# A change to a kernel

A Trainium2 kernel in raw Bass. Each change is traced through the code before it is run; then its result is given, and at the end why.

## The inputs

From the reference program:

~~~python
D_MODEL = 1024
BATCH = 1
SEQ = 256
DEPTH = 1
DEC_BATCH = 8
DEC_SEQ = 8
PAST_LEN = 1024
PAGE_SIZE = 128
GLA_HEADS = 4
GLA_DK = D_MODEL // 2 // GLA_HEADS
GLA_DV = D_MODEL // GLA_HEADS
GLA_LOWRANK = 16
GLA_GATE_NORM = 16.0
GLA_CHUNK = 16
MOBA_HEADS = 8
MOBA_HD = 64
MOBA_BLOCK = 256
MOBA_TOPK = 3
MOBA_QCHUNK = 16
ROPE_THETA = 10000.0
N_EXPERTS = 32
TOP_K = 4
D_FF = D_MODEL
SWIGLU_LIMIT = 7.0
SWIGLU_ALPHA = 1.702
MOE_BLOCK = 128
EPS = 1e-6
GLA_KW = GLA_HEADS * GLA_DK
GLA_VW = GLA_HEADS * GLA_DV
MOBA_W = MOBA_HEADS * MOBA_HD
IN_SPLITS = (GLA_KW, GLA_KW, GLA_VW, GLA_VW, GLA_LOWRANK, MOBA_W, MOBA_W, MOBA_W, D_MODEL, D_MODEL)
IN_WIDTH = 2 * GLA_KW + 2 * GLA_VW + GLA_LOWRANK + 3 * MOBA_W + 2 * D_MODEL
kernel_name = 'hybrid_gla_moba_moe_decode_step'
_drawn_inputs = setup_inputs
def setup_inputs(seed: int = 0) -> dict:
    key = jax.random.key(seed)
    ks = jax.random.split(key, 32)
    n_pages = PAST_LEN // PAGE_SIZE
    n_used = DEC_BATCH * n_pages
    n_pool = n_used + (n_used + 3) // 4
    def nrm(k, shape, scale):
        return jax.random.normal(k, shape, jnp.float32) * scale
    D = D_MODEL
    return {
        'x_prompt': nrm(ks[0], (BATCH, SEQ, D), 1.0),
        'x_sample': nrm(ks[1], (DEC_BATCH, DEC_SEQ, D), 1.0),
        'cache_k': nrm(ks[2], (DEPTH, n_pool, PAGE_SIZE, MOBA_HEADS, MOBA_HD), 1.0),
        'cache_v': nrm(ks[3], (DEPTH, n_pool, PAGE_SIZE, MOBA_HEADS, MOBA_HD), 1.0),
        'state_gla': nrm(ks[4], (DEPTH, DEC_BATCH, GLA_HEADS, GLA_DK, GLA_DV), 1.0),
        'page_table': jax.random.permutation(ks[5], n_pool)[:n_used].reshape(DEC_BATCH, n_pages).astype(jnp.int32),
        'c_prompt': nrm(ks[6], (BATCH, D), 1.0),
        'c_sample': nrm(ks[7], (DEC_BATCH, D), 1.0),
        'w_ada': nrm(ks[8], (DEPTH, D, 6 * D), D ** -0.5),
        'b_ada': nrm(ks[9], (DEPTH, 6 * D), 0.01),
        'g_norm1': 1.0 + nrm(ks[10], (DEPTH, D), 0.02),
        'w_in': nrm(ks[11], (DEPTH, D, IN_WIDTH), D ** -0.5),
        'w_gla_a2': nrm(ks[12], (DEPTH, GLA_LOWRANK, GLA_KW), GLA_LOWRANK ** -0.5),
        'b_gla_a2': nrm(ks[13], (DEPTH, GLA_KW), 0.1),
        'g_gla_head': 1.0 + nrm(ks[14], (DEPTH, GLA_DV), 0.02),
        'w_proj_gla': nrm(ks[15], (DEPTH, GLA_VW, D), GLA_VW ** -0.5),
        'w_proj_moba': nrm(ks[16], (DEPTH, MOBA_W, D), MOBA_W ** -0.5),
        'w_out': nrm(ks[17], (DEPTH, D, D), D ** -0.5),
        'g_norm2': 1.0 + nrm(ks[18], (DEPTH, D), 0.02),
        'w_router': nrm(ks[19], (DEPTH, D, N_EXPERTS), D ** -0.5),
        'b_router': nrm(ks[20], (DEPTH, N_EXPERTS), 0.01),
        'w_gate_up': nrm(ks[21], (DEPTH, N_EXPERTS, D, 2 * D_FF), D ** -0.5),
        'b_gate_up': nrm(ks[22], (DEPTH, N_EXPERTS, 2 * D_FF), 0.01),
        'w_down': nrm(ks[23], (DEPTH, N_EXPERTS, D_FF, D), D_FF ** -0.5),
        'b_down': nrm(ks[24], (DEPTH, N_EXPERTS, D), 0.01),
        'g_final': 1.0 + nrm(ks[25], (D,), 0.02),
    }
def setup_inputs(seed=0):
    import zlib
    import numpy as np
    out = dict(_drawn_inputs(seed))
    spreads = {}
    factors = {'g_norm1': 2.721,
     'g_gla_head': 3.607,
     'b_gate_up': 38.225,
     'b_down': 55.177,
     'g_final': 7.639,
     'g_norm2': 3.526,
     'b_router': 6.247}
    for name, (base, spread) in spreads.items():
        noise = np.random.default_rng([zlib.crc32(name.encode()), seed]).standard_normal(out[name].shape)
        drawn = base * np.exp(spread * noise) if base else spread * noise
        out[name] = __import__('jax').numpy.asarray(drawn.astype(out[name].dtype))
    for name, factor in factors.items():
        out[name] = (out[name] * factor).astype(out[name].dtype)
    return out
~~~

## The kernel

This version passes the check below. Parts that the changes do not touch are left out, as marked.

~~~python
from contextlib import ExitStack
import concourse.bass as bass
from concourse import mybir
F32 = mybir.dt.float32
I32 = mybir.dt.int32
U32 = mybir.dt.uint32
ACT = mybir.ActivationFunctionType
ALU = mybir.AluOpType
AX = mybir.AxisListType.X
P = 128
D = 1024
KD = D // P
NP_TOK, NB, LS = 256, 8, 8
NS_TOK = NB * LS
T = NP_TOK + NS_TOK
TILES = ((0, 128), (128, 128), (256, 64))
GH, DK, DV = 4, 128, 256
CH = 16
MH, HD = 8, 64
# ... lines 20 to 25 left out
LEVELS = (16, 32, 64)
CLAMP = 38.0 * GATE_NORM
EPS = 1e-6
NE, TOPK = 32, 4
BT = 64
# ... lines 31 to 37 stand in the diff
SLOT = 4096
RING = 6
PRE = 4
NMEM = 28248
# ... lines 42 to 45 left out
for _name, _n in (("ident", 128), ("ones", 128), ("gla_p", 512), ("gla_s", 64), ("rows_s", 8),
                  ("causal", 384), ("own", 512), ("cos", 96), ("sin", 96), ("before", 128), ("iota", 64), ("stack", 32),
                  ("tri", 16), ("scan", 320), ("row0", 64), ("half", 1)):
# ... lines 49 to 51 left out
def constants():
# ... lines 53 to 65 left out
    col = np.arange(64)[None, :]
    for b in range(NB):
        c["own"][:, 64 * b:64 * b + 64] = np.where((col // LS == b) & (col % LS <= r % LS), 0, NEG)
    half = HD // 2
    inv = (np.float32(1.0) / (np.float32(10000.0) ** (np.arange(half, dtype=np.float32) / np.float32(half)))).astype(np.float32)
    for t, (t0, n) in enumerate(TILES):
# ... lines 72 to 86 left out
class Steps:
    def __init__(self, engine, sem):
        self.engine, self.sem, self.fixed, self.local, self.loop, self.per = engine, sem, 0, 0, None, 0
    def link(self, ins):
        ins.then_inc(self.sem, 1)
        self.local += 1
        done = self.fixed + self.local
        self.engine.wait_ge(self.sem, done if self.loop is None else self.loop * self.per + done)
    def enter(self, loop, per):
        self.fixed, self.local, self.loop, self.per = self.fixed + self.local, 0, loop, per
    def leave(self, times):
        assert self.local == self.per, (self.local, self.per)
        self.fixed, self.local, self.loop = self.fixed + times * self.per, 0, None
def decoder_layer(nc, x_prompt, x_sample, cache_k, cache_v, state_gla, page_table, c_prompt, c_sample,
                  w_ada, b_ada, g_norm1, w_in, w_gla_a2, b_gla_a2, g_gla_head, w_proj_gla, w_proj_moba,
                  w_out, g_norm2, w_router, b_router, w_gate_up, b_gate_up, w_down, b_down, g_final, consts,
                  y_prompt, y_sample, k_prompt, v_prompt, gla_prompt, k_sample, v_sample, gla_sample):
    with ExitStack() as ctx:
        def sb(name, shape, dt=F32):
            return ctx.enter_context(nc.sbuf_tensor(name, shape, dt))
# ... lines 107 to 113 stand in the diff
        def part(base, at, *dims):
            n = 1
            for d in dims:
                n *= d
            v = base[:, at:at + n]
            if len(dims) == 2:
                v = v.rearrange("p (a b) -> p a b", b=dims[1])
            if len(dims) == 3:
                v = v.rearrange("p (a b c) -> p a b c", b=dims[1], c=dims[2])
            return v
        cst = mem[:, 0:NCST]
        def const(name):
            a, n = CST[name]
            return mem[:, a:a + n]
# ... lines 128 to 176 left out
        colC = part(mem, small + 104, 16)
        colD = part(mem, small + 120, 16)
        eps = part(mem, small + 136, 1)
# ... lines 180 to 198 left out
        m0 = o + 10752
        bias = [part(mem, m0, 3072), part(mem, m0 + 3072, 3072)]
        x_in = [part(mem, m0 + 6144, D), part(mem, m0 + 7168, D)]
        xeT = [part(mem, m0 + 8192, KD, BT), part(mem, m0 + 8704, KD, BT)]
        glu = part(mem, m0 + 9216, 512)
        lin = part(mem, m0 + 9728, 512)
        sig = part(mem, m0 + 10240, 512)
        act_m = part(mem, m0 + 10752, 512)
        actT = part(mem, m0 + 11264, 4, 2, BT)
        y_out = [part(mem, m0 + 11776, 512), part(mem, m0 + 12288, 512)]
        r0 = o + 5120
# ... lines 210 to 219 left out
        col = part(mem, r0 + 912, 3, NE)
        lg_f = part(mem, r0 + 1772, T)
        rtmp = part(mem, m0 + 9216, 3, TOPK, NE)
        row_k = part(mem, m0 + 9600, 3 * TOPK)
        col_k = part(mem, m0 + 9612, 3 * TOPK)
        row_oh = part(mem, m0 + 9624, 3 * TOPK, BT)
        col_oh = part(mem, m0 + 10392, 3 * TOPK, NCOL)
        asgf = part(mem, r0 + 1136, 3 * TOPK)
        gates = part(mem, r0 + 1148, 3, TOPK)
        gsum = part(mem, r0 + 1160, 3)
        xcmp = part(mem, r0 + 1164, NX, NE)
        gate_p = part(mem, o + 2560, D)
        gate_s = part(mem, o + 3584, D)
# ... lines 233 to 248 stand in the diff
        land = [sem(f"land{i}") for i in range(RING)]
        slot_used = sem("slot_used")
        s0_used = sem("s0_used")
        cst_in, vec_in, c_in, x_in_s, wsm_in, pt_in = (sem(n) for n in ("cst_in", "vec_in", "c_in", "x_land", "wsm_in", "pt_in"))
        dve_step, act_step, eps_sb = sem("dve_step"), sem("act_step"), sem("eps_sb")
        vecT_ps, vecT_sb, c_exp, c_silu, cT_ps, cT_sb = (sem(n) for n in ("vecT_ps", "vecT_sb", "c_exp", "c_silu", "cT_ps", "cT_sb"))
        xT_ps, xT_sb, sq_sb, ss_ps = (sem(n) for n in ("xT_ps", "xT_sb", "sq_sb", "ss_ps"))
        ada_ps, mod_rows, modT_ps, mod_done = (sem(n) for n in ("ada_ps", "mod_rows", "modT_ps", "mod_done"))
        hp_sb, h_done, hs_done, rms_sb = sem("hp_sb"), sem("h_done"), sem("hs_done"), sem("rms_sb")
        fm_ps, fm_sb, gr_sb, tm_ps, tm_sb = (sem(n) for n in ("fm_ps", "fm_sb", "gr_sb", "tm_ps", "tm_sb"))
        gla_d, gla_a, q128_sb = sem("gla_d"), sem("gla_a"), sem("q128_sb")
        kt_ps, kt_sb, km_sb, qm_sb, att_ps, att_sb, d_ps, s_new, o_part = (
            sem(n) for n in ("kt_ps", "kt_sb", "km_sb", "qm_sb", "att_ps", "att_sb", "d_ps", "s_new", "o_part"))
        o_sq, o_norm, ot_ps, ot_sb = (sem(n) for n in ("o_sq", "o_norm", "ot_ps", "ot_sb"))
        ms_ps, ms_max, ms_exp, mt_ps, mt_sb, mo_ps, mo_sb, mot_ps, mot_sb = (
            sem(n) for n in ("ms_ps", "ms_max", "ms_exp", "mt_ps", "mt_sb", "mo_ps", "mo_sb", "mot_ps", "mot_sb"))
        q_sb, kt2_ps, kt2_sb, cs_ps, cs_max, cs_exp, cp_ps, cp_a, cp_d, co_ps, co_sb, cot_ps, cot_sb = (
            sem(n) for n in ("q_sb", "kt2_ps", "kt2_sb", "cs_ps", "cs_max", "cs_exp", "cp_ps", "cp_a", "cp_d",
                             "co_ps", "co_sb", "cot_ps", "cot_sb"))
        pj_ps, pj_sb, sq2_sb, ss2_ps, rt_ps, h2t_ps, h2t_sb, h2_out = (
            sem(n) for n in ("pj_ps", "pj_sb", "sq2_sb", "ss2_ps", "rt_ps", "h2t_ps", "h2t_sb", "h2_out"))
        asg_in, lgf_ps, lgf_sb, picked, rank_ps, hot_sb, slots_ps, g_max, g_exp, ix_done, route_done = (
            sem(n) for n in ("asg_in", "lgf_ps", "lgf_sb", "picked", "rank_ps", "hot_sb", "slots_ps", "g_max", "g_exp",
                             "ix_done", "route_done"))
# ... lines 273 to 284 stand in the diff
        N_GQ, N_GK, N_TM, N_GR = 4, 5, (6, 8, 10, 12, 14), (16, 18)
        N_S0, N_BA, N_CACHE, N_PROJ = 21, 23, 27, 43
        N_PRE = 48
        w_in2 = w_in[0]
# ... lines 289 to 313 left out
        for half in range(2):
# ... lines 315 to 321 left out
        def wait_item(eng, n):
            eng.wait_ge(land[n % PRE], landed[n])
# ... lines 324 to 327 left out
        def _(sp):
# ... lines 329 to 395 left out
            def expert_slot(e, s):
                if s < PRE:
                    sp.dma_start(ring[:, s, :].rearrange("p (k n) -> p k n", k=2),
                                 w_gate_up[0, bass.ds(e, 1), 2 * P * s:2 * P * (s + 1), :].rearrange("o (k p) n -> p (o k) n", p=P)).then_inc(land[s], 16)
                else:
                    k = s - PRE
                    sp.dma_start(ring[:, s, :].rearrange("p (k n) -> p k n", k=4),
                                 w_down[0, bass.ds(e, 1), 4 * P * k:4 * P * (k + 1), :].rearrange("o (k p) n -> p (o k) n", p=P)).then_inc(land[s], 16)
            def expert_bias(e, par):
                sp.dma_start(bias[par][0:1, 0:2 * D], b_gate_up[0, bass.ds(e, 1), :]).then_inc(b_land[par], 16)
                sp.dma_start(bias[par][0:1, 2 * D:3 * D], b_down[0, bass.ds(e, 1), :]).then_inc(b_land[par], 16)
# ... lines 407 to 410 left out
            sp.dma_start(gfin, g_final.rearrange("(o d) -> o d", o=1).to_broadcast([P, D])).then_inc(gfin_in, 16)
            for t, (t0, n) in enumerate(TILES):
                sp.wait_ge(h2t_sb, 2 * t + 2)
                sp.dma_start(h2_rows[t0:t0 + n, :], h2_tok[0:n, t, :]).then_inc(h2_out, 16)
# ... lines 415 to 418 left out
            sp.wait_ge(zero_sb, 2)
# ... lines 420 to 434 left out
            with sp.If(n_extra > 0):
                with sp.Fori(0, NX) as i:
                    with sp.If(i < n_extra):
                        e = sp.value_load(eid[0:1, bass.ds(i, 1)], min_val=0, max_val=NE - 1)
                        sp.wait_ge(slot_used, (i + NE) * RING)
                        expert_bias(e, 0)
# ... lines 441 to 455 stand in the diff
            sp.wait_ge(v_out, 32)
            sp.wait_ge(gs_out, 16)
            sp.wait_ge(s0_used, 32)
        @block.tensor
        def _(pe):
            mm = nc.tensor.matmul
            def tr(out, in_, n=P):
                return nc.tensor.transpose(out, in_, ident[0:n, 0:n])
            pe.wait_ge(cst_in, 16)
            pe.wait_ge(vec_in, 80)
            tr(ps[:, 0, 0:NVEC], vraw[0:NVEC, :], NVEC).then_inc(vecT_ps, 1)
# ... lines 467 to 642 left out
            def prompt_scores(h):
# ... lines 644 to 646 left out
                bank = 2 + h % 2
# ... lines 648 to 656 left out
            def prompt_values(h):
# ... lines 658 to 660 left out
                bank, hs = 6 + h % 2, slice(h * HD, (h + 1) * HD)
# ... lines 662 to 797 left out
            for tt in range(3):
                nn, cols = TILES[tt][1], slice(NE * (tt + 1), 4 * NE)
# ... lines 800 to 804 left out
            pe.wait_ge(gate_x_sb, 1)
            for i in range(10):
                pe.wait_ge(h2t_sb, i + 3)
                for q in range(4):
                    m, cols = 4 * (i % 2) + q, slice(q * P, (q + 1) * P)
                    if i < 2:
                        last = mm(ps[:, (6 + i) % 4, cols], modT[:, 5, m, 0:1].to_broadcast([P, P]), ident, start=True, stop=True)
                    elif i < 4:
                        last = mm(ps[0:NS_TOK, (6 + i) % 4, cols], gate_x[:, m, :], ident, start=True, stop=True)
                    else:
                        t0, n = TILES[(i - 4) // 2]
                        last = tr(ps[0:n, (6 + i) % 4, cols], xT[:, m, t0:t0 + n])
                last.then_inc(h2t_ps, 1)
# ... lines 818 to 835 stand in the diff
                for s in range(PRE):
                    pe.wait_ge(land[s], weights + land0[s])
# ... lines 838 to 870 stand in the diff
                with pe.Fori(0, NX) as i:
# ... lines 872 to 881 stand in the diff
            act.wait_ge(c_in, 32)
            a.activation(cexp[0:9, :], craw[0:9, :], ACT.Exp, scale=-1.0).then_inc(c_exp, 1)
            for k in range(KD):
                act.wait_ge(xT_ps, k + 1)
                a.copy(xT[:, k, :], ps[:, 2 + k % 3, 0:T]).then_inc(xT_sb, 1)
# ... lines 887 to 889 left out
            a.activation(rstd, ps[:, 5, 0:T], ACT.Sqrt, scale=1.0 / D, bias=eps).then_inc(rms_sb, 1)
            def shifted(shift, before):
                for k in range(KD):
                    act.wait_ge(hp_sb, before + k + 1)
                    a.activation(hT[:, k, 0:NP_TOK], hT[:, k, 0:NP_TOK], ACT.Identity, bias=modT[:, shift, k, 0:1]).then_inc(h_done, 1)
            shifted(0, 0)
            for n in range(13):
                act.wait_ge(fm_ps, n + 1)
                bank = ps[:, n % 3, 0:T]
                if n == 0:
                    a.copy(gaT[0:16, :], bank[0:16, :]).then_inc(fm_sb, 1)
                elif n < 5:
                    a.copy(gqT[:, n - 1, :], bank).then_inc(fm_sb, 1)
                elif n < 9:
                    a.copy(gkT[:, n - 5, :], bank).then_inc(fm_sb, 1)
                else:
                    h = n - 9
                    a.activation(elT[:, h, :], bank, ACT.Identity, bias=vT[:, V_BA2 + h:V_BA2 + h + 1]).then_inc(fm_sb, 1)
# ... lines 908 to 910 left out
            a.activation(eqT, eqT, ACT.Ln, bias=1.0).then_inc(gla_a, 1)
            act.wait_ge(gla_d, 3)
            a.activation(ekT, eqT, ACT.Exp, scale=-1.0 / GATE_NORM).then_inc(act_step, 1)
            act.wait_ge(act_step, 2)
            a.activation(eqT, eqT, ACT.Exp, scale=1.0 / GATE_NORM).then_inc(act_step, 1)
            a.activation(e0T, bT, ACT.Exp, scale=1.0 / GATE_NORM).then_inc(gla_a, 1)
            act.wait_ge(gla_d, 4)
            a.activation(elT, elT, ACT.Exp, scale=1.0 / GATE_NORM).then_inc(gla_a, 1)
# ... lines 919 to 921 left out
            for n in range(21, 29):
                act.wait_ge(fm_ps, n + 1)
                which, p = divmod(n - 21, 4)
                a.copy((mqT, mkT)[which][:, p, :], ps[:, n % 3, 0:T]).then_inc(fm_sb, 1)
# ... lines 926 to 941 left out
            for h in range(MH):
# ... lines 943 to 949 left out
                for t, (c0, c1) in enumerate(((0, P), (P, 3 * P))):
                    last = a.activation(e[:, c0:c1], x[:, c0:c1], ACT.Exp, scale=HD ** -0.5, bias=colB[:, 2 * (h % 2) + t:2 * (h % 2) + t + 1],
                                        accum_out=colC[:, 2 * (h % 2) + t:2 * (h % 2) + t + 1])
# ... lines 953 to 961 left out
            def cache_keys(b):
                for jj in range(8):
                    act.wait_ge(kt2_ps, b * 8 + jj + 1)
                    f = jj % 2
                    a.copy(kTs[:, jj // 2, 512 * f:512 * f + 512], ps[:, jj % 4, :]).then_inc(kt2_sb, 1)
            def cache_exp(b):
# ... lines 968 to 975 left out
                a.copy(pto[0:NS_TOK, :], ps[0:NS_TOK, 2, 0:P]).then_inc(cp_a, 1)
# ... lines 977 to 982 left out
            a.activation(rstd, ps[:, 4, 0:T], ACT.Sqrt, scale=1.0 / D, bias=eps).then_inc(rms_sb, 1)
            shifted(3, KD)
            act.wait_ge(lgf_ps, 1)
            a.copy(lg_f, ps[:, 5, 0:T]).then_inc(lgf_sb, 1)
            for j in range(6):
# ... lines 988 to 990 left out
                a.copy(h2_tok[0:n, t, 512 * f:512 * f + 512], ps[0:n, j % 4, :]).then_inc(h2t_sb, 1)
            act.wait_ge(g_max, 1)
            for t, (t0, n) in enumerate(TILES):
                last = a.activation(gates[0:n, t, :], top[0:n, t, 0:TOPK], ACT.Exp, bias=colD[0:n, t:t + 1], accum_out=gsum[0:n, t:t + 1])
            last.then_inc(g_exp, 1)
            for i in range(10):
# ... lines 997 to 999 left out
                half = slice(512 * (i % 2), 512 * (i % 2) + 512)
                if i < 4:
                    n = P if i < 2 else NS_TOK
                    to = (gate_p if i < 2 else gate_s)[0:n, half]
                else:
# ... lines 1005 to 1055 stand in the diff
            st = Steps(dve, dve_step)
            link = st.link
            v.memset(eps, EPS).then_inc(eps_sb, 1)
            link(v.memset(scT, 0.0))
# ... lines 1060 to 1074 left out
            def modulation(g):
# ... lines 1076 to 1079 left out
                for j in range(4):
                    src = ps[:, 7, :].rearrange("p (c r) -> p c r", c=4)[:, :, 32 * j:32 * j + 9]
                    add = vT[:, V_BADA + 16 * g + 4 * j:V_BADA + 16 * g + 4 * j + 4, None].to_broadcast([P, 4, 9])
# ... lines 1083 to 1086 left out
            def modulated(shift):
# ... lines 1088 to 1090 left out
                v.tensor_tensor(hs, hs, modT[:, shift, :, 1:9, None].to_broadcast([P, KD, NB, LS]), ALU.add).then_inc(hs_done, 1)
# ... lines 1092 to 1125 left out
                        last = v.tensor_tensor_scan(bT[:, h, :], const("scan"), elT[:, h, :], 0.0, ALU.mult, ALU.add)
# ... lines 1127 to 1159 left out
            for n in range(15):
                c, t = divmod(n, 3)
                rows = TILES[t][1]
                dve.wait_ge(tm_ps, n + 1)
                bank = ps[0:rows, 3 + t, :]
                if t == 2:
# ... lines 1166 to 1168 left out
                    if c in (2, 3):
                        link(last)
                        bank = raw[0:rows, :]
# ... lines 1172 to 1226 left out
            def gated(t):
                t0, n = TILES[t]
# ... lines 1229 to 1302 left out
            def queries(b):
                for hh in range(2):
                    rows = slice(64 * hh, 64 * hh + 64)
# ... lines 1306 to 1339 left out
            def cache_out(b):
                dve.wait_ge(cot_ps, b + 1)
                for hh in range(2):
                    rows = slice(64 * hh, 64 * hh + 64)
# ... lines 1344 to 1346 left out
            def projected(n):
                which, m = divmod(n, KD)
                dve.wait_ge(pj_ps, n + 1)
                bank = ps[:, n % 4, 0:T]
# ... lines 1351 to 1406 left out
                    last = v.tensor_scalar(oh[:, t, k, :], const("iota")[:, 0:NE], topf[:, t, k:k + 1], None, ALU.is_equal)
# ... lines 1408 to 1424 left out
            link(v.scalar_tensor_tensor(xtra, xend, float(NE - 1), xtra, ALU.add, ALU.subtract))
            v.scalar_tensor_tensor(pos, nblk, float(-BT), pos, ALU.mult, ALU.add)
            link(v.tensor_tensor(cnt, const("iota")[:, 0:NE], xtra, ALU.subtract))
            link(v.tensor_tensor(col, col, cnt[:, None, :].to_broadcast([P, 3, NE]), ALU.mult))
            v.tensor_tensor(rtmp, oh, pos[:, :, None, :].to_broadcast([P, 3, TOPK, NE]), ALU.mult)
            link(v.tensor_tensor(col, col, nblk, ALU.add))
            v.tensor_reduce(row_k.rearrange("p (t k) -> p t k", k=TOPK), rtmp, AX, ALU.add)
            link(v.tensor_tensor(col, col, xtra[:, None, :].to_broadcast([P, 3, NE]), ALU.add))
            link(v.tensor_tensor(rtmp, oh, col[:, :, None, :].to_broadcast([P, 3, TOPK, NE]), ALU.mult))
            v.tensor_tensor(row_oh, row_k[:, :, None].to_broadcast([P, 3 * TOPK, BT]), const("iota")[:, None, :].to_broadcast([P, 3 * TOPK, BT]), ALU.is_equal)
# ... lines 1435 to 1447 stand in the diff
            link(v.tensor_scalar(cnt[0:1, 0:NX], cnt[0:1, 0:NX], float(NE - 1), None, ALU.min))
            link(v.tensor_copy(cnt[0:1, NX:NX + 1], xend[0:1, NE - 1:NE]))
            v.tensor_copy(eid[0:1, :], cnt[0:1, 0:NX + 1]).then_inc(route_done, 1)
            dve.wait_ge(g_exp, 1)
            for t, (t0, n) in enumerate(TILES):
                last = v.reciprocal(gsum[0:n, t:t + 1], gsum[0:n, t:t + 1])
            link(last)
# ... lines 1455 to 1497 stand in the diff
            g.iota(asg[:].rearrange("p (t k) -> p t k", k=TOPK), pattern=[[P * TOPK, 3], [1, TOPK]], base=-FREE, channel_multiplier=TOPK).then_inc(asg_in, 1)
            pool.wait_ge(pt_in, 16)
            def value_pages(b, par):
                n = N_CACHE + 2 * par + 1
                for j in range(NPAGES):
                    page = pool.value_load(ptab[0:1, bass.ds(b * NPAGES + j, 1)], min_val=0, max_val=cache_k.shape[1] - 1)
                    pool.dma_start(item(n)[:, j, :], v_pages[bass.ds(page, 1)].rearrange("o s n -> s (o n)")).then_inc(v_land[par], 16)
# ... lines 1505 to 1507 left out
            with pool.Fori(1, NB // 2) as i:
                for par in range(2):
                    b = i * 2 + par
                    pool.wait_ge(co_ps, b - 1)
                    pool.sem_inc(turns, 1)
                    value_pages(b, par)
            pool.wait_ge(pj_sb, 24)
            for par in range(2):
                g.memset(bias[par], 0.0).then_inc(zero_sb, 1)
            for par in range(2):
                g.memset(x_in[par], 0.0).then_inc(zero_sb, 1)
            pool.wait_ge(ix_done, 1)
            pool.wait_ge(h2_out, 48)
            pool.wait_ge(zero_sb, 4)
            def gather(par, col, turn):
                g.tensor_copy(tok_col[0:BT, par:par + 1], tok_ix[0:BT, bass.ds(col, 1)]).then_inc(ix_sb, 1)
                pool.wait_ge(ix_sb, turn)
                pool.sem_inc(turns, 1)
# ... lines 1526 to 1549 stand in the diff
            n_extra = pool.value_load(eid[0:1, NX:NX + 1], min_val=0, max_val=NX)
# ... lines 1551 to 1577 stand in the diff
_OUTS = [(1, 256, 1024), (8, 8, 1024), (1, 1, 256, 8, 64), (1, 1, 256, 8, 64), (1, 1, 4, 128, 256),
         (1, 8, 8, 8, 64), (1, 8, 8, 8, 64), (1, 8, 4, 128, 256)]
def kernel(**inputs):
    import numpy as np
# ... lines 1582 to 1586 left out
    args = [nc.dram_tensor(n, a.shape, mybir.dt.from_np(a.dtype), kind="ExternalInput").ap() for n, a in arrays.items()]
# ... lines 1588 to 1591 left out
~~~

## The check

Each version is built for the chip and then run in the instruction-level simulator with its race detector on. The run must end, and the outputs must be finite and agree with the reference within bounds. A version can fail by a data race, a semaphore race, a deadlock, NaN or inf, wrong values, a read of memory that it has not written, or a refusal by the build. The simulator fills memory that was never written with NaN and refuses most reads of bytes that still belong to an earlier tile.

## Change 1, to the kernel above

~~~diff
--- before.py
+++ after.py
@@ -31,7 +31,6 @@
 NX = 19
 NCOL = 52
 FREE = 4096
-TAIL = (2, 0, 1)
 LIMIT, ALPHA = 7.0, 1.702
 C_GQ, C_GK, C_GV, C_GR, C_GA = 0, 512, 1024, 2048, 3072
 C_MQ, C_MK, C_MV, C_BA, C_BB = 3088, 3600, 4112, 4624, 5648
@@ -107,7 +106,6 @@
         def sem(name):
             return ctx.enter_context(nc.semaphore(name))
         h2_rows = nc.dram_tensor("h2_rows", [T, D], F32, kind="Internal").ap()
-        y_rows = nc.dram_tensor("y_rows", [T * TOPK * 2, D // 2], F32, kind="Internal").ap()
         ring = sb("ring", [P, RING, SLOT])
         mem = sb("mem", [P, NMEM])
         late = ring[:, PRE:RING, :].rearrange("p a b -> p (a b)")
@@ -233,16 +231,19 @@
         gate_x = part(mem, m0 + 8192, KD, NS_TOK)
         x_res = h2_tok
         gfin = part(mem, g0 + 6144, D)
-        ysum = part(mem, m0, 3, D)
+        gate_sl = part(mem, r0 + 2100, NCOL)
+        slot_oh = part(mem, m0 + 11016, 3 * TOPK, NCOL)
+        spread = [part(mem, o, T), part(mem, o + T, T)]
+        y_gated = part(mem, o + 2 * T, D)
+        tok_row = const("scan")
         ssq = part(mem, r0 + 2092, 3)
         rinv = part(mem, r0 + 2095, 3)
         topi = sb("topi", [P, 3, 8], U32)
         asg = sb("asg", [P, 3 * TOPK], I32)
         slots = sb("slots", [P, NCOL], I32)
         tok_ix = sb("tok_ix", [P, NCOL], I32)
-        row_ix = sb("row_ix", [P, NCOL], I32)
+        tok_f = sb("tok_f", [P, NCOL])
         tok_col = sb("tok_col", [P, 2], I32)
-        row_col = sb("row_col", [P, 2], I32)
         eid = sb("eid", [P, NX + 1], I32)
         ptab = sb("ptab", [P, NB * NPAGES], I32)
         ps = ctx.enter_context(nc.psum_tensor("ps", [P, 8, 512], F32))
@@ -273,12 +274,13 @@
         v_land = [sem("v_land0"), sem("v_land1")]
         x_land = [sem("xg_land0"), sem("xg_land1")]
         b_land = [sem("b_land0"), sem("b_land1")]
-        y_sent = [sem("y_sent0"), sem("y_sent1")]
         ix_sb, xe_ps, xe_sb, glu_sb, sig_sb, act_sb, at_ps, at_sb, y_sb = (
             sem(n) for n in ("ix_sb", "xe_ps", "xe_sb", "glu_sb", "sig_sb", "act_sb", "at_ps", "at_sb", "y_sb"))
-        dve_moe, zero_sb, moe_done, y_free, gfin_in, gate_x_sb, dve_tail, pool_tail = (
-            sem(n) for n in ("dve_moe", "zero_sb", "moe_done", "y_free", "gfin_in", "gate_x_sb", "dve_tail", "pool_tail"))
-        y_in, y1_sb, x3_sb, rms3_sb, rinv_sb, out_sb = ([sem(f"{w}{t}") for t in range(3)] for w in ("y_in", "y1_sb", "x3_sb", "rms3_sb", "rinv_sb", "out_sb"))
+        dve_moe, zero_sb, gfin_in, gate_x_sb, hot2_sb, gsl_ps, gsl_sb = (
+            sem(n) for n in ("dve_moe", "zero_sb", "gfin_in", "gate_x_sb", "hot2_sb", "gsl_ps", "gsl_sb"))
+        spread_sb, comb_ps, gated_sb, sum_sb, last_ps, last_sb = (
+            sem(n) for n in ("spread_sb", "comb_ps", "gated_sb", "sum_sb", "last_ps", "last_sb"))
+        x3_sb, rms3_sb, rinv_sb, out_sb = ([sem(f"{w}{t}") for t in range(3)] for w in ("x3_sb", "rms3_sb", "rinv_sb", "out_sb"))
         turns = sem("turns")
         k_out, v_out, gs_out, y_stored = (sem(n) for n in ("k_out", "v_out", "gs_out", "y_stored"))
         N_ADA = [[0, 1, 2, 3], [7, 9, 11, 13], [15, 17, 19, 20]]
@@ -441,15 +443,11 @@
                         for s in range(RING):
                             expert_slot(e, s)
                     sp.nop()
-            sp.wait_ge(moe_done, 1)
-            for t in TAIL:
-                t0, n = TILES[t]
-                sp.dma_start(ring[0:n, t, :], y_rows[t0 * 8:(t0 + n) * 8, :].rearrange("(p a) d -> p (a d)", a=8)).then_inc(y_in[t], 16)
             for t in (0, 1, 2):
                 t0, n = TILES[t]
                 sp.wait_ge(out_sb[t], 1)
                 out = y_prompt[0, t0:t0 + n, :] if t < 2 else y_sample.rearrange("b l d -> (b l) d")
-                sp.dma_start(out, ysum[0:n, t, :]).then_inc(y_stored, 16)
+                sp.dma_start(out, x_res[0:n, t, :]).then_inc(y_stored, 16)
             sp.wait_ge(gfin_in, 16)
             sp.wait_ge(y_stored, 48)
             sp.wait_ge(k_out, 32)
@@ -818,18 +816,18 @@
             pe.wait_ge(hot_sb, 1)
             for j in range(3 * TOPK):
                 nn = TILES[j // TOPK][1]
-                last = mm(ps[0:BT, 7, 0:NCOL], row_oh[0:nn, j, :], col_oh[0:nn, j, :], start=j == 0, stop=j == 3 * TOPK - 1)
+                last = mm(ps[0:BT, 7, 0:NCOL], row_oh[0:nn, j, :], slot_oh[0:nn, j, :], start=j == 0, stop=j == 3 * TOPK - 1)
             last.then_inc(slots_ps, 1)
-            def xe_transposes(par, n, gathered):
+            def xe_transposes(par, gathered):
                 pe.wait_ge(x_land[par], gathered)
                 pe.sem_inc(turns, 1)
                 for k in range(KD):
-                    last = tr(ps[:, par, k * BT:(k + 1) * BT], x_in[par][0:BT, k * P:(k + 1) * P], BT)
+                    last = tr(ps[:, 0, k * BT:(k + 1) * BT], x_in[par][0:BT, k * P:(k + 1) * P], BT)
                 last.then_inc(xe_ps, 1)
             def gate_up_bias(par, biases):
                 pe.wait_ge(b_land[par], biases)
                 for q in range(4):
-                    out = ps[64 * (q % 2):64 * (q % 2) + 64, 2 + 2 * (q // 2) + par, :]
+                    out = ps[64 * (q % 2):64 * (q % 2) + 64, 2 + q // 2, :]
                     mm(out, const("row0"), bias[par][:, 512 * q:512 * q + 512], start=True, stop=False)
             def gate_up(par, n, weights):
                 pe.wait_ge(xe_sb, n + 1)
@@ -838,33 +836,81 @@
                     w = ring[:, s, :].rearrange("p (k n) -> p k n", k=2)
                     for k in range(2):
                         for q in range(4):
-                            out = ps[64 * (q % 2):64 * (q % 2) + 64, 2 + 2 * (q // 2) + par, :]
+                            out = ps[64 * (q % 2):64 * (q % 2) + 64, 2 + q // 2, :]
                             last = mm(out, xeT[par][:, 2 * s + k, :], w[:, k, 512 * q:512 * q + 512], start=False, stop=s == 3 and k == 1)
                     last.then_inc(slot_used, 1)
-            def down(par, n, weights):
+            def down(par, n, weights, copied):
                 pe.wait_ge(act_sb, n + 1)
                 for c in range(4):
-                    last = tr(ps[:, 6, c * P:(c + 1) * P], act_m[:, c * P:(c + 1) * P])
+                    last = tr(ps[:, 1, c * P:(c + 1) * P], act_m[:, c * P:(c + 1) * P])
                 last.then_inc(at_ps, 1)
+                pe.wait_ge(xe_sb, copied)
                 for f in range(2):
-                    mm(ps[64 * f:64 * f + 64, 7, :], const("row0"), bias[par][:, 2048 + 512 * f:2560 + 512 * f], start=True, stop=False)
+                    mm(ps[64 * f:64 * f + 64, 0, :], const("row0"), bias[par][:, 2048 + 512 * f:2560 + 512 * f], start=True, stop=False)
                 pe.wait_ge(at_sb, n + 1)
                 for s in range(2):
                     pe.wait_ge(land[PRE + s], weights)
                     w = ring[:, PRE + s, :].rearrange("p (k n) -> p k n", k=4)
                     for k in range(4):
                         for f in range(2):
-                            last = mm(ps[64 * f:64 * f + 64, 7, :], actT[:, k, s, :], w[:, k, 512 * f:512 * f + 512], start=False, stop=s == 1 and k == 3)
+                            last = mm(ps[64 * f:64 * f + 64, 0, :], actT[:, k, s, :], w[:, k, 512 * f:512 * f + 512], start=False, stop=s == 1 and k == 3)
                     last.then_inc(slot_used, 1)
+            def combine(par, t, bank, done):
+                t0, n = TILES[t]
+                for f in range(2):
+                    rows = slice(64 * f, 64 * f + 64)
+                    last = mm(ps[0:n, bank + f, :], spread[par][rows, t0:t0 + n], y_out[par][rows, :], start=True, stop=True)
+                last.then_inc(done, 1)
+            def expert(par, n, turn):
+                pe.wait_ge(y_sb, n)
+                xe_transposes(1 - par, turn * 16)
+                pe.wait_ge(spread_sb, n)
+                for t in range(2):
+                    pe.wait_ge(gated_sb, n * 3 + (t - 4))
+                    combine(1 - par, t, 4 + 2 * ((1 - par + t) % 2), comb_ps)
+                down(par, n, (n + 1) * 16, n + 2)
+                pe.wait_ge(gated_sb, n * 3 - 2)
+                combine(1 - par, 2, 4 + 2 * ((3 - par) % 2), comb_ps)
+                gate_up_bias(1 - par, turn * 32)
+                gate_up(1 - par, n + 1, (n + 2) * 16)
             pe.wait_ge(ix_done, 1)
             pe.wait_ge(h2t_sb, 16)
-            with pe.Fori(0, NE // 2) as i:
-                for par in range(2):
-                    n = i * 2 + par
-                    gate_up_bias(par, (i + 1) * 32)
-                    xe_transposes(par, n, (i + 1) * 16)
-                    gate_up(par, n, (n + 1) * 16)
-                    down(par, n, (n + 1) * 16)
+            gate_up_bias(0, 32)
+            xe_transposes(0, 16)
+            gate_up(0, 0, 16)
+            pe.wait_ge(hot2_sb, 1)
+            for j in range(3 * TOPK):
+                nn = TILES[j // TOPK][1]
+                last = mm(ps[0:BT, 7, BT:BT + NCOL], row_oh[0:nn, j, :], col_oh[0:nn, j, :], start=j == 0, stop=j == 3 * TOPK - 1)
+            last.then_inc(gsl_ps, 1)
+            pe.wait_ge(xe_sb, 1)
+            xe_transposes(1, 16)
+            down(0, 0, 16, 2)
+            gate_up_bias(1, 32)
+            gate_up(1, 1, 32)
+            pe.wait_ge(y_sb, 1)
+            xe_transposes(0, 32)
+            pe.wait_ge(spread_sb, 1)
+            combine(0, 0, 4, comb_ps)
+            combine(0, 1, 6, comb_ps)
+            down(1, 1, 32, 3)
+            pe.wait_ge(gated_sb, 1)
+            combine(0, 2, 4, comb_ps)
+            gate_up_bias(0, 64)
+            gate_up(0, 2, 48)
+            with pe.Fori(0, NE // 2 - 2) as i:
+                expert(0, i * 2 + 2, i + 2)
+                expert(1, i * 2 + 3, i + 3)
+            expert(0, NE - 2, NE // 2)
+            n = NE - 1
+            pe.wait_ge(y_sb, n)
+            pe.wait_ge(spread_sb, n)
+            for t in range(2):
+                pe.wait_ge(gated_sb, 3 * n + t - 4)
+                combine(0, t, 4 + 2 * t, comb_ps)
+            down(1, n, (n + 1) * 16, n + 1)
+            pe.wait_ge(gated_sb, 3 * n - 2)
+            combine(0, 2, 4, comb_ps)
             pe.wait_ge(route_done, 1)
             n_extra = pe.value_load(eid[0:1, NX:NX + 1], min_val=0, max_val=NX)
             with pe.If(n_extra > 0):
@@ -872,10 +918,24 @@
                     with pe.If(i < n_extra):
                         n = i + NE
                         gate_up_bias(0, (i + (NE // 2 + 1)) * 32)
-                        xe_transposes(0, n, (i + (NE // 2 + 1)) * 16)
+                        pe.wait_ge(y_sb, n)
+                        xe_transposes(0, (i + (NE // 2 + 1)) * 16)
                         gate_up(0, n, (n + 1) * 16)
-                        down(0, n, (n + 1) * 16)
+                        down(0, n, (n + 1) * 16, n + 1)
+                        pe.wait_ge(y_sb, n + 1)
+                        pe.wait_ge(spread_sb, n + 1)
+                        pe.wait_ge(gated_sb, n * 3 - 3)
+                        combine(0, 0, 4, comb_ps)
+                        combine(0, 1, 6, comb_ps)
+                        pe.wait_ge(gated_sb, n * 3 - 2)
+                        combine(0, 2, 4, comb_ps)
+                        pe.wait_ge(gated_sb, n * 3)
                     pe.nop()
+            pe.wait_ge(y_sb, NE)
+            pe.wait_ge(spread_sb, NE)
+            pe.wait_ge(gated_sb, 3 * (NE - 1))
+            for t in range(3):
+                combine(1, t, (4, 6, 2)[t], last_ps)
         @block.scalar
         def _(act):
             a = nc.scalar
@@ -1005,51 +1065,43 @@
                     n = TILES[(i - 4) // 2][1]
                     to = x_res[0:n, (i - 4) // 2, half]
                 a.copy(to, ps[0:n, (6 + i) % 4, :]).then_inc(h2t_sb, 1)
-            def expert(par, n):
+            def tokens_in(par, n):
                 act.wait_ge(xe_ps, n + 1)
-                a.copy(xeT[par], ps[:, par, :].rearrange("p (k n) -> p k n", n=BT)).then_inc(xe_sb, 1)
+                a.copy(xeT[par], ps[:, 0, :].rearrange("p (k n) -> p k n", n=BT)).then_inc(xe_sb, 1)
+            def sigmoid(n):
                 act.wait_ge(glu_sb, n + 1)
                 a.activation(sig, glu, ACT.Sigmoid, scale=ALPHA).then_inc(sig_sb, 1)
+            def act_rows(n):
                 act.wait_ge(at_ps, n + 1)
-                a.copy(actT, ps[:, 6, :].rearrange("p (c f n) -> p c f n", c=4, f=2)).then_inc(at_sb, 1)
-            with act.Fori(0, NE // 2) as i:
+                a.copy(actT, ps[:, 1, :].rearrange("p (c f n) -> p c f n", c=4, f=2)).then_inc(at_sb, 1)
+            tokens_in(0, 0)
+            with act.Fori(0, NE // 2 - 1) as i:
                 for par in range(2):
-                    expert(par, i * 2 + par)
+                    n = i * 2 + par
+                    sigmoid(n)
+                    tokens_in(1 - par, n + 1)
+                    act_rows(n)
+            sigmoid(NE - 2)
+            tokens_in(1, NE - 1)
+            act_rows(NE - 2)
+            sigmoid(NE - 1)
+            act_rows(NE - 1)
             act.wait_ge(route_done, 1)
             n_extra = act.value_load(eid[0:1, NX:NX + 1], min_val=0, max_val=NX)
             with act.If(n_extra > 0):
                 with act.Fori(0, NX) as i:
                     with act.If(i < n_extra):
-                        expert(0, i + NE)
+                        tokens_in(0, i + NE)
+                        sigmoid(i + NE)
+                        act_rows(i + NE)
                     act.nop()
-            for t in TAIL:
-                n = TILES[t][1]
-                act.wait_ge(y_in[t], 16)
-                for k in (range(TOPK) if t == 2 else (1,)):
-                    yk = ring[0:n, t, D * k:D * (k + 1)]
-                    a.activation(yk, yk, ACT.Copy, scale=gates[0:n, t, k:k + 1]).then_inc(y1_sb[t], 1)
-            for t in (0, 2, 1):
+            a.activation(colC[:, 0:1], eps, ACT.Sqrt)
+            for t in range(3):
                 n = TILES[t][1]
                 act.wait_ge(x3_sb[t], 1)
-                a.activation(ring[0:n, 3 + t, 0:D], ysum[0:n, t, :], ACT.Square, accum_out=ssq[0:n, t:t + 1]).then_inc(rms3_sb[t], 1)
+                a.activation(ring[0:n, 3 + t, 0:D], x_res[0:n, t, :], ACT.Square, accum_out=ssq[0:n, t:t + 1]).then_inc(rms3_sb[t], 1)
                 act.wait_ge(rms3_sb[t], 1)
                 a.activation(ssq[0:n, t:t + 1], ssq[0:n, t:t + 1], ACT.Sqrt, scale=1.0 / D, bias=eps[0:n]).then_inc(rms3_sb[t], 1)
-            act.wait_ge(rinv_sb[2], 1)
-            a.activation(ring[0:NS_TOK, 2, 0:D], ysum[0:NS_TOK, 2, :], ACT.Copy, scale=rinv[0:NS_TOK, 2:3]).then_inc(rms3_sb[2], 1)
-        def combined(v, eng, link, t):
-            n = TILES[t][1]
-            eng.wait_ge(y_in[t], 16)
-            eng.wait_ge(y1_sb[t], 1)
-            y = ring[0:n, t, :].rearrange("p (k d) -> p k d", k=TOPK)
-            acc = ysum[0:n, t, :]
-            link(v.scalar_tensor_tensor(acc, y[:, 0, :], gates[0:n, t, 0:1], y[:, 1, :], ALU.mult, ALU.add))
-            for k in range(2, TOPK):
-                link(v.scalar_tensor_tensor(acc, y[:, k, :], gates[0:n, t, k:k + 1], acc, ALU.mult, ALU.add))
-            link(v.tensor_tensor(acc, acc, gate_p[0:n, :], ALU.mult))
-            v.tensor_tensor(acc, acc, x_res[0:n, t, :], ALU.add).then_inc(x3_sb[t], 1)
-        def final_norm(v, t):
-            n = TILES[t][1]
-            v.scalar_tensor_tensor(ysum[0:n, t, :], ysum[0:n, t, :], rinv[0:n, t:t + 1], gfin[0:n, :], ALU.mult, ALU.mult).then_inc(out_sb[t], 1)
         @block.vector
         def _(dve):
             v = nc.vector
@@ -1435,13 +1487,16 @@
             link(v.tensor_reduce(col_k.rearrange("p (t k) -> p t k", k=TOPK), rtmp, AX, ALU.add))
             link(v.tensor_tensor(col_oh, col_k[:, :, None].to_broadcast([P, 3 * TOPK, NCOL]),
                                  const("iota")[:, None, 0:NCOL].to_broadcast([P, 3 * TOPK, NCOL]), ALU.is_equal))
-            v.tensor_tensor(col_oh, col_oh, asgf[:, :, None].to_broadcast([P, 3 * TOPK, NCOL]), ALU.mult).then_inc(hot_sb, 1)
+            v.tensor_tensor(slot_oh, col_oh, asgf[:, :, None].to_broadcast([P, 3 * TOPK, NCOL]), ALU.mult).then_inc(hot_sb, 1)
             dve.wait_ge(slots_ps, 1)
             for half in range(2):
                 last = v.tensor_scalar(slots[BT * half:BT * half + BT, :], ps[0:BT, 7, 0:NCOL], float(FREE), None, ALU.add)
             link(last)
-            v.tensor_scalar(tok_ix[0:BT, :], slots[0:BT, :], 2, None, ALU.logical_shift_right)
-            v.tensor_scalar(row_ix[:], slots[:], 2.0, const("half"), ALU.mult, ALU.add).then_inc(ix_done, 1)
+            v.tensor_scalar(tok_ix[:], slots[:], 2, None, ALU.logical_shift_right).then_inc(ix_done, 1)
+            dve.wait_ge(ix_done, 1)
+            v.tensor_copy(tok_f[:], tok_ix[:])
+            for b in range(T // 64):
+                v.tensor_scalar(tok_row[:, 64 * b:64 * b + 64], const("iota"), 64.0 * b, None, ALU.add)
             link(v.tensor_tensor(xcmp[0:1], xend[0:1, None, :].to_broadcast([1, NX, NE]),
                                  const("iota")[0:1, 0:NX, None].to_broadcast([1, NX, NE]), ALU.is_le))
             link(v.tensor_reduce(cnt[0:1, 0:NX], xcmp[0:1], AX, ALU.add))
@@ -1455,43 +1510,93 @@
             for t, (t0, n) in enumerate(TILES):
                 last = v.tensor_scalar(gates[0:n, t, :], gates[0:n, t, :], gsum[0:n, t:t + 1], None, ALU.mult)
             link(last)
-            def expert(par, n):
+            for t0, t1, n in ((0, 2, P), (2, 3, NS_TOK)):
+                js = slice(TOPK * t0, TOPK * t1)
+                g = gates[0:n, t0:t1, :].rearrange("p t k -> p (t k)")[:, :, None].to_broadcast([n, TOPK * (t1 - t0), NCOL])
+                last = v.tensor_tensor(col_oh[0:n, js, :], col_oh[0:n, js, :], g, ALU.mult)
+            last.then_inc(hot2_sb, 1)
+            def activated(n):
                 dve.wait_ge(slot_used, n * RING + PRE)
-                v.tensor_scalar(glu, ps[:, 2 + par, :], LIMIT, None, ALU.min).then_inc(glu_sb, 1)
-                v.tensor_scalar(lin, ps[:, 4 + par, :], LIMIT, -LIMIT, ALU.min, ALU.max).then_inc(dve_moe, 1)
+                v.tensor_scalar(glu, ps[:, 2, :], LIMIT, None, ALU.min).then_inc(glu_sb, 1)
+                v.tensor_scalar(lin, ps[:, 3, :], LIMIT, -LIMIT, ALU.min, ALU.max).then_inc(dve_moe, 1)
                 dve.wait_ge(dve_moe, n * 2 + 1)
                 dve.wait_ge(glu_sb, n + 1)
                 v.scalar_tensor_tensor(lin, lin, 1.0, glu, ALU.add, ALU.mult).then_inc(dve_moe, 1)
                 dve.wait_ge(dve_moe, n * 2 + 2)
                 dve.wait_ge(sig_sb, n + 1)
                 v.tensor_tensor(act_m, lin, sig, ALU.mult).then_inc(act_sb, 1)
+            def expert_rows(par, n):
                 dve.wait_ge(slot_used, n * RING + RING)
-                dve.wait_ge(y_free, n + 1)
-                v.tensor_copy(y_out[par], ps[:, 7, :]).then_inc(y_sb, 1)
-            with dve.Fori(0, NE // 2) as i:
+                v.tensor_copy(y_out[par], ps[:, 0, :]).then_inc(y_sb, 1)
+                v.tensor_scalar(spread[par], tok_row, tok_f[:, bass.ds(n, 1)], gate_sl[:, bass.ds(n, 1)], ALU.is_equal, ALU.mult).then_inc(spread_sb, 1)
+            def summed(t, bank):
+                n = TILES[t][1]
+                g = (gate_s if t == 2 else gate_p)[0:n, :]
+                return (v.tensor_tensor(y_gated[0:n, :].rearrange("p (f d) -> p f d", f=2), ps[0:n, bank:bank + 2, :],
+                                        g.rearrange("p (f d) -> p f d", f=2), ALU.mult),
+                        lambda: v.tensor_tensor(x_res[0:n, t, :], x_res[0:n, t, :], y_gated[0:n, :], ALU.add))
+            def add_rows(t, bank, tiles):
+                dve.wait_ge(comb_ps, tiles + 1)
+                dve.wait_ge(sum_sb, tiles)
+                first, second = summed(t, bank)
+                first.then_inc(gated_sb, 1)
+                dve.wait_ge(gated_sb, tiles + 1)
+                second().then_inc(sum_sb, 1)
+            activated(0)
+            dve.wait_ge(gsl_ps, 1)
+            for half in range(2):
+                last = v.tensor_copy(gate_sl[BT * half:BT * half + BT, :], ps[0:BT, 7, BT:BT + NCOL])
+            last.then_inc(gsl_sb, 1)
+            dve.wait_ge(gsl_sb, 1)
+            expert_rows(0, 0)
+            activated(1)
+            dve.wait_ge(comb_ps, 1)
+            first, second = summed(0, 4)
+            first.then_inc(gated_sb, 1)
+            dve.wait_ge(gated_sb, 1)
+            second().then_inc(sum_sb, 1)
+            add_rows(1, 6, 1)
+            expert_rows(1, 1)
+            add_rows(2, 4, 2)
+            with dve.Fori(0, NE // 2 - 1) as i:
                 for par in range(2):
-                    expert(par, i * 2 + par)
+                    n = i * 2 + (2 + par)
+                    activated(n)
+                    add_rows(0, 6 - 2 * par, n * 3 - 3)
+                    add_rows(1, 4 + 2 * par, n * 3 - 2)
+                    dve.wait_ge(comb_ps, n * 3 - 3)
+                    expert_rows(par, n)
+                    add_rows(2, 6 - 2 * par, n * 3 - 1)
+            dve.wait_ge(sum_sb, 3 * (NE - 1))
             dve.wait_ge(route_done, 1)
             n_extra = dve.value_load(eid[0:1, NX:NX + 1], min_val=0, max_val=NX)
             with dve.If(n_extra > 0):
                 with dve.Fori(0, NX) as i:
                     with dve.If(i < n_extra):
-                        expert(0, i + NE)
+                        n = i + NE
+                        activated(n)
+                        dve.wait_ge(comb_ps, n * 3 - 3)
+                        expert_rows(0, n)
+                        add_rows(0, 4, n * 3 - 3)
+                        add_rows(1, 6, n * 3 - 2)
+                        add_rows(2, 4, n * 3 - 1)
+                        dve.wait_ge(sum_sb, n * 3)
                     dve.nop()
             dve.wait_ge(gfin_in, 16)
-            st = Steps(dve, dve_tail)
-            def row_rms(t):
+            for t in range(3):
+                dve.wait_ge(last_ps, t + 1)
+                first, second = summed(t, (4, 6, 2)[t])
+                first.then_inc(last_sb, 1)
+                dve.wait_ge(last_sb, t + 1)
+                if t:
+                    dve.wait_ge(x3_sb[t - 1], 1)
+                second().then_inc(x3_sb[t], 1)
+            for t in range(3):
+                n = TILES[t][1]
                 dve.wait_ge(rms3_sb[t], 2)
-                n = TILES[t][1]
                 v.reciprocal(rinv[0:n, t:t + 1], ssq[0:n, t:t + 1]).then_inc(rinv_sb[t], 1)
                 dve.wait_ge(rinv_sb[t], 1)
-            combined(v, dve, st.link, 0)
-            combined(v, dve, st.link, 1)
-            row_rms(0)
-            final_norm(v, 0)
-            row_rms(2)
-            row_rms(1)
-            final_norm(v, 1)
+                v.scalar_tensor_tensor(x_res[0:n, t, :], x_res[0:n, t, :], rinv[0:n, t:t + 1], gfin[0:n, :], ALU.mult, ALU.mult).then_inc(out_sb[t], 1)
         @block.gpsimd
         def _(pool):
             g = nc.gpsimd
@@ -1526,24 +1631,13 @@
                 pool.indirect_dma_start(out=x_in[par][0:BT, :], out_offset=None, in_=h2_rows,
                                         in_offset=bass.IndirectOffsetOnAxis(ap=tok_col[0:BT, par:par + 1], axis=0),
                                         bounds_check=T - 1, oob_is_err=False).then_inc(x_land[par], 16)
-            def scatter(par, col, turn):
-                g.tensor_copy(row_col[:, par:par + 1], row_ix[:, bass.ds(col, 1)]).then_inc(ix_sb, 1)
-                pool.wait_ge(ix_sb, turn)
-                pool.sem_inc(turns, 1)
-                pool.indirect_dma_start(out=y_rows, out_offset=bass.IndirectOffsetOnAxis(ap=row_col[:, par:par + 1], axis=0),
-                                        in_=y_out[par], in_offset=None, bounds_check=T * TOPK * 2 - 1, oob_is_err=False).then_inc(y_sent[par], 16)
-            pool.sem_inc(y_free, 2)
             gather(0, 0, 1)
             gather(1, 1, 2)
             with pool.Fori(0, NE // 2) as i:
                 for par in range(2):
                     n = i * 2 + par
-                    pool.wait_ge(y_sb, n + 1)
-                    scatter(par, n, n * 2 + 3)
                     pool.wait_ge(xe_ps, n + 1)
-                    gather(par, n + 2, n * 2 + 4)
-                    pool.wait_ge(y_sent[par], (i + 1) * 16)
-                    pool.sem_inc(y_free, 1)
+                    gather(par, n + 2, n + 3)
             pool.wait_ge(x_land[0], 16 * (NE // 2 + 1))
             pool.wait_ge(x_land[1], 16 * (NE // 2 + 1))
             pool.wait_ge(route_done, 1)
@@ -1551,27 +1645,10 @@
             with pool.If(n_extra > 0):
                 with pool.Fori(0, NX) as i:
                     with pool.If(i < n_extra):
-                        pool.wait_ge(y_sb, i + NE + 1)
-                        scatter(0, i + NE, i * 2 + 2 * NE + 3)
-                        gather(0, i + NE + 1, i * 2 + 2 * NE + 4)
-                        pool.wait_ge(y_sent[0], (i + (NE // 2 + 1)) * 16)
-                        pool.sem_inc(y_free, 1)
+                        pool.wait_ge(xe_ps, i + NE + 1)
+                        gather(0, i + NE + 1, i + NE + 3)
                         pool.wait_ge(x_land[0], (i + (NE // 2 + 2)) * 16)
                     pool.nop()
-            pool.nop().then_inc(moe_done, 1)
-            pool.wait_ge(g_exp, 1)
-            pool.wait_ge(gfin_in, 16)
-            link = Steps(pool, pool_tail).link
-            n = NS_TOK
-            y = ring[0:n, 2, :].rearrange("p (k d) -> p k d", k=TOPK)
-            acc = ysum[0:n, 2, :]
-            for k in range(1, TOPK):
-                pool.wait_ge(y1_sb[2], k + 1)
-                link(g.tensor_tensor(acc, y[:, 0, :] if k == 1 else acc, y[:, k, :], ALU.add))
-            link(g.tensor_tensor(acc, acc, gate_s[0:n, :], ALU.mult))
-            g.tensor_tensor(acc, acc, x_res[0:n, 2, :], ALU.add).then_inc(x3_sb[2], 1)
-            pool.wait_ge(rms3_sb[2], 3)
-            g.tensor_tensor(acc, y[:, 0, :], gfin[0:n, :], ALU.mult).then_inc(out_sb[2], 1)
 _INS = ['x_prompt', 'x_sample', 'cache_k', 'cache_v', 'state_gla', 'page_table', 'c_prompt', 'c_sample',
         'w_ada', 'b_ada', 'g_norm1', 'w_in', 'w_gla_a2', 'b_gla_a2', 'g_gla_head', 'w_proj_gla', 'w_proj_moba',
         'w_out', 'g_norm2', 'w_router', 'b_router', 'w_gate_up', 'b_gate_up', 'w_down', 'b_down', 'g_final']
~~~

### Trace

1. The hunks, in order.
- `TAIL`, `y_rows`, `row_ix`, `row_col`, `y_sent`, `y_free`, `moe_done` and the pool tail go.
- New views: `gate_sl` (r0+2100, 52), `slot_oh` (m0+11016, 12*52=624), `spread` (o, two of 320), `y_gated` (o+640, 1024), `tok_row` = const scan. New tensor `tok_f`.
- SP stores `x_res` instead of `ysum`.
- PE: expert banks become 0 (xe and down), 1 (act transpose), 2/3 (gate/up), 4-7 and later 2/3 (combine). The loop is software pipelined.
- ACT: loop split; tail reads `x_res`. DVE: `spread`, `add_rows`, tail. Pool: gathers only.

2. Views. `rtmp` is m0+9216 to 9600, `row_k` 9600, `col_k` 9612, `row_oh` 9624+768=10392, `col_oh` 10392+624=11016, `slot_oh` 11016 to 11640. `x_in` ends at m0+8192, `gate_x` is 8192 to 8704. `actT` is m0+11264 to 11776, `act_m` 10752 to 11264, `glu` 9216, `lin` 9728, `sig` 10240 to 10752. `y_out` starts at 11776. So `row_oh` and `col_oh` share bytes with `glu`, `lin`, `sig`, `act_m`. The second routing product reads `row_oh` and `col_oh` after `gate_up(0, 0, 16)`.

3. Does DVE overwrite `row_oh` (9624 to 10392) while PE still reads it? DVE runs `activated(0)` right after `hot2_sb`: `dve.wait_ge(slot_used, n * RING + PRE)` is 4, met at the end of `gate_up(0,0,16)`. Then `v.tensor_scalar(glu, ps[:, 2, :], ...)` writes 9216 to 9728 and `lin` writes 9728 to 10240. PE after `gate_up` issues `pe.wait_ge(hot2_sb, 1)`, then twelve matmuls reading `row_oh[0:nn, j, :]` at 9624+64j and `col_oh` at 10392+52j, and only then `gsl_ps` increments. DVE waits for `gsl_ps` only after `activated(0)`: the text is `activated(0)` then `dve.wait_ge(gsl_ps, 1)`. Between slot_used=4 and the `glu` write nothing orders DVE behind those matmuls.

4. Is the overlap real? `row_oh` covers m0+9624 to 10392 on all partitions; j=0 occupies 9624 to 9688, inside `glu` (9216 to 9728). j=2 onward lies in `lin` (9728 to 10240). `sig` at 10240 to 10752 covers row_oh j=10, 11 and `col_oh` j=0 to 6; ACT writes it after `glu_sb`. The printed constructors are `glu = part(mem, m0 + 9216, 512)` and `row_oh = part(mem, m0 + 9624, 3 * TOPK, BT)`, same base `m0`, and the diff does not move them. `NB` of 8 and BT 64 confirm the sizes: 12*64=768.

5. Could an unprinted wait close it? The whole of `activated` is in the diff: it waits `slot_used` 4 before `glu`, then `dve_moe`, `glu_sb`, `sig_sb`. `slot_used` 4 is also increased by earlier weights' use? In the old kernel `slot_used` served `n * RING + PRE`, so its count starts with expert 0; its fourth increment is on the last matmul of s=3 in `gate_up(0, 0, 16)`. That matmul precedes the routing product on PE. TensorE matmuls complete in program order, so the fourth increment says nothing about later matmuls. In the earlier version only the first product read these views, and `slots_ps` closed it before `ix_done`.

6. Does PE wait for DVE before the product in a way that forces order? `hot2_sb` is incremented by DVE before `activated(0)`. If DVE is late, PE sits at `hot2_sb`; slot_used is already 4, so DVE passes straight from the `hot2_sb` product to the `glu` write, while PE starts twelve matmuls. If DVE is early, it wakes with slot_used=4 as PE begins the same matmuls. On both schedules the first writes meet the reads, with no ordering edge.

7. DVE's own part: `hot2_sb` multiply writes `col_oh` from 10392; `glu` and `lin` do not touch it. The `col_oh` read by the `slot_oh` product and then rewritten in place follows `slots_ps` and several linked steps. This closes.

8. Bank 7 at columns 64 to 116: `start=j == 0` clears the bits of bank 7; the first product was read before `ix_done`, on which PE waits. DVE's copy of `gate_sl` precedes `expert_rows(0, 0)`, and the first combine on bank 7 waits `spread_sb` 1, issued after. Closed.

9. `x_in` gather: `pool.wait_ge(xe_ps, n + 1)` before `gather(par, n + 2, n + 3)`; `ix_sb` turns run 1, 2, then 3 to 34. Extra: `i + NE + 3` starts at 35. Counts agree. `gather` column 33 lies inside 52.

10. Bank 0: `xe_transposes(1)` in the prologue waits `xe_sb` 1. In `expert(0,2,2)`, `y_sb` 2 precedes writing bank 0, and DVE copied the down rows by then. `down(..., n + 2)` waits `xe_sb` 4, ACT's copy of expert 3. Closed.

11. Combine counts: `comb_ps` after the prologue is 3. For n=2: waits `gated_sb` 2 and 3, then 4 (`n*3-2`) before tile 2. DVE gives gated 4 after comb 4. Last n=31: 89, 90, 91 against 90 products before it. DVE's loop runs n=2 to 31 and ends at 93 sums; PE's total is 3+29*3+3=93. No cycle appears. `act_m` at n=1 is rewritten after `slot_used` 10, which follows down(0). Closed.

12. `spread` at o and `y_gated` up to o+1664 lie below `gate_p` (o+2560); `x_res` is `h2_tok`, whose DRAM copy is awaited by ACT only in unprinted lines. `tok_row` overwrites the scan constant after its last printed use. `tok_f` is written from [:] of `tok_ix`, both slot halves filled. No further fault is printed.

13. Forecast: the decisive place is DVE writing `glu` and `lin` over `row_oh` while PE's gate-slot product reads it. The two engines have no edge between them, so a race detector should report it on any schedule. Wrong gate values would be the secondary effect.

Verdict before the run: it fails with a data race (chance of passing: 4 in 100).

### Result

The version failed with a data race.

~~~text
RaceCondition: Single-core race (core 0)
WRITE(mem) without proper synchronization with prior op READ(mem) which is PE instruction #1859, but this WRITE is only synchronized with PE instructions through #1858.
Prior Instruction I-2944 :  PE Matmult wait:S[hot2_sb]>=1 out=[dt.float32@ps_set+3648:[[4096, 64], [1, 52]]] in=[dt.float32@mem_set+23697:[[28248, 128], [1, 52]], dt.float32@mem_set+22929:[[28248, 128], [1, 64]]] start_tensor_calc=True stop_tensor_calc=False tile_size=(128, 64) tile_position=(0, 0) 
Current Instruction I-5184 : DVE TensorScalarPtr wait:S[slot_used]>=4 out=[dt.float32@mem_set+22521:[[28248, 128], [1, 512]]] in=[dt.float32@ps_set+1024:[[4096, 128], [1, 512]], 7] op0=AluOpType.min reverse0=False op1=AluOpType.bypass reverse1=False apply_transpose=False is_tensor_scalar_addr=False is_scalar_tensor_tensor=False is_tensor_tensor_scan=False negate_second_output=False  update:S[glu_sb]++1
~~~

## Trying a fix

Step 3 found it: I-5184 is the `glu` write at 22521, through 23032; I-2944 reads `row_oh` j=0 at 22929. Waiting for `gsl_ps` before `activated(0)` covers `lin` and `sig` too. The tail likewise rewrites `y_gated` before `x3_sb[t - 1]`; that wait moves up.

~~~diff
--- before.py
+++ after.py
@@ -1543,6 +1543,6 @@
                 dve.wait_ge(gated_sb, tiles + 1)
                 second().then_inc(sum_sb, 1)
+            dve.wait_ge(gsl_ps, 1)
             activated(0)
-            dve.wait_ge(gsl_ps, 1)
             for half in range(2):
                 last = v.tensor_copy(gate_sl[BT * half:BT * half + BT, :], ps[0:BT, 7, BT:BT + NCOL])
@@ -1586,9 +1586,9 @@
             for t in range(3):
                 dve.wait_ge(last_ps, t + 1)
+                if t:
+                    dve.wait_ge(x3_sb[t - 1], 1)
                 first, second = summed(t, (4, 6, 2)[t])
                 first.then_inc(last_sb, 1)
                 dve.wait_ge(last_sb, t + 1)
-                if t:
-                    dve.wait_ge(x3_sb[t - 1], 1)
                 second().then_inc(x3_sb[t], 1)
             for t in range(3):
~~~

`gsl_ps` follows all twelve reads, and the ACT write of `sig` follows `glu_sb`, so the aliases close. PE needs only `hot2_sb`, already raised, to reach `gsl_ps`: no cycle. The tail wait needs only the preceding sum. No count or space changes. The remaining risk is a hidden overlap in left-out lines, especially at `o` or in `x_res`; the printed waits otherwise agree, so a pass is likely. Chance of passing: 83 in 100.

The patched version passed the check.

The run confirms that the patched version passes the check; it was not run on a chip. The moved `gsl_ps` wait cures the fault and gives up the overlap of expert 0's `glu` and `lin` with the gate-slot product. The `y_gated` hunk was not tested alone, so its need is not proven.

The forecast's "PE needs only `hot2_sb`" is false: `gate_up_bias`, `xe_transposes` and `gate_up` first wait for `b_land`, `x_land`, `xe_sb` and `land`. Nothing printed makes one of these depend on the moved DVE lines; part of the SP code that raises `land` and `b_land` is left out, and the run did not deadlock.

## Why change 1 failed

The deciding rule is in the code and the message: a semaphore orders only what precedes its increment. Before the change no routing product followed `slots_ps`, and DVE passed that wait ahead of every expert's `glu` and `lin` writes. The Trainium skill (TensorE) says matmuls complete in program order, so `gsl_ps`, on the last product, covers all twelve.

A chip could be harmed: the architecture overview calls unsynchronised access by independent engines a real hazard, and overwritten one-hot rows would give wrong gates.

The trace in hindsight. The forecast was right, by the reported pair. Step 3 decided it, with step 5 showing that `slot_used` 4 precedes the product.

Step 4 is false in "j=2 onward lies in `lin`": `lin` holds j = 2 to 8 whole and parts of 1 and 9; j = 10 and 11 lie in `sig`. Its "`col_oh` j=0 to 6" is also slightly off: j = 6 runs from 10704 to 10756, so its last four columns lie past the end of `sig`, in `act_m`. `NB` does not confirm the sizes either: the 12 in 12*64 is `3 * TOPK`.

Step 6's "On both schedules the first writes meet the reads" is a timing guess; only the missing order is shown. Step 12 says "No further fault is printed" without testing the tail, where the failing version rewrites `y_gated` before `dve.wait_ge(x3_sb[t - 1], 1)`. The patched version moves that wait up, but no run shows whether the old order would have been reported. The `x_res` remark in step 12 rests on left-out lines. Step 13's "The two engines have no edge between them" is too wide: `hot2_sb` and `slot_used` join them, and what is missing is an edge from the product's reads to the `glu` write. The result settles the missing edge on `row_oh`.

To carry over. When a change adds a later read of a scratch view, find the next overwrite of those bytes and check that it waits, directly or through other waits, for an increment that comes with the completion of the read or after it.
